# A change to a kernel

A Trainium2 kernel in Tile. Each change is traced through the code before it is run; then its result is given, and at the end why.

## The inputs

From the reference program:

~~~python
D_MODEL = 2048
BATCH = 1
SEQ = 512
DEPTH = 2
GRID_W = 64
CTX_LEN = 256
EPS = 1e-6
CHUNK = 128
A_WIDTH = D_MODEL // 2
A_GROUPS = 8
A_GROUP_DIM = A_WIDTH // A_GROUPS
B_HEADS = 8
B_QK_DIM = 64
B_V_DIM = 2 * B_QK_DIM
B_QK_WIDTH = B_HEADS * 2 * B_QK_DIM
B_WIDTH = B_HEADS * B_V_DIM
Q_BLOCK = 128
ROPE_BASE = 10000.0
C_WIDTH = D_MODEL
C_CONV_W = 31
C_PAD = (C_CONV_W - 1) // 2
A_U_END = A_WIDTH
A_V_END = A_U_END + A_WIDTH
A_G_END = A_V_END + A_WIDTH
B_Q_END = A_G_END + B_QK_WIDTH
B_K_END = B_Q_END + B_QK_WIDTH
B_V_END = B_K_END + B_WIDTH
EVEN_IN = B_V_END + B_WIDTH
EVEN_MIX = A_WIDTH + B_WIDTH
ODD_IN = 3 * C_WIDTH
N_EVEN = (DEPTH + 1) // 2
N_ODD = DEPTH // 2
kernel_name = "hybrid_gmlp_diffattn_conformer_prefix_dit"
_first_inputs = setup_inputs
~~~

The reference program's inputs, by name, type and shape:

~~~text
x: float32 [1, 512, 2048]
c: float32 [1, 2048]
ctx: float32 [1, 256, 2048]
c_ctx: float32 [2048]
e_norm_g: float32 [1, 2048]
e_ada_w: float32 [1, 2048, 6144]
e_ada_b: float32 [1, 6144]
e_w_in: float32 [1, 2048, 7168]
e_a_vnorm_g: float32 [1, 1024]
e_a_ws: float32 [1, 8, 128, 128]
e_a_bs: float32 [1, 8, 128]
e_b_qnorm_g: float32 [1, 64]
e_b_knorm_g: float32 [1, 64]
e_b_lambda: float32 [1, 4, 64]
e_b_onorm_g: float32 [1, 128]
e_w_out: float32 [1, 2048, 2048]
o_norm_g: float32 [1, 2048]
o_ada_w: float32 [1, 2048, 6144]
o_ada_b: float32 [1, 6144]
o_w_in: float32 [1, 2048, 6144]
o_dw_w: float32 [1, 31, 2048]
o_dw_b: float32 [1, 2048]
o_ln_g: float32 [1, 2048]
o_ln_b: float32 [1, 2048]
o_w_out: float32 [1, 2048, 2048]
~~~

## The kernel

This version passes the check below. Parts that the changes do not touch are left out, as marked.

~~~python
import math
from contextlib import ExitStack
import numpy as np
import concourse.bass as bass
import concourse.tile as tile
from concourse import mybir
from concourse.masks import make_identity
from concourse._compat import with_exitstack
F32 = mybir.dt.float32
F32R = mybir.dt.float32r
AF = mybir.ActivationFunctionType
ALU = mybir.AluOpType
AX = mybir.AxisListType
PSUM = bass.MemoryType.PSUM
DRAM = bass.MemoryType.DRAM
P = 128
D = 2048
KT = D // P
T = 512
NT = T // P
TC = 256
NTC = TC // P
TA = T + TC
GRID_W = 64
EPS = 1e-6
H = 8
DH = 64
AW = 1024
TAPS = 31
PAD = 15
C_U, C_AV, C_AG, C_Q, C_K, C_BV, C_BG = 0, 1024, 2048, 3072, 4096, 5120, 6144
W_AHEAD = 100
E_AHEAD = 600
F0 = 2
F1 = 3
FP = 24
LAMBDA_INIT = 0.8 - 0.6 * math.exp(-0.3 * 0)
@with_exitstack
def hybrid_layers_kernel(
    ctx: ExitStack,
    tc: tile.TileContext,
    x, c, cx, c_ctx, e_norm_g, e_ada_w, e_ada_b, e_w_in, e_a_vnorm_g, e_a_ws, e_a_bs,
    e_b_qnorm_g, e_b_knorm_g, e_b_lambda, e_b_onorm_g, e_w_out, o_norm_g, o_ada_w, o_ada_b,
    o_w_in, o_dw_w, o_dw_b, o_ln_g, o_ln_b, o_w_out, rope_cos, rope_sin, out,
):
    nc = tc.nc
    V, A, G, PE, SP = nc.vector, nc.scalar, nc.gpsimd, nc.tensor, nc.sync
    x, cx, out = x[0], cx[0], out[0]
    e_ada_w, e_w_in, e_w_out = e_ada_w[0], e_w_in[0], e_w_out[0]
    o_ada_w, o_w_in, o_w_out = o_ada_w[0], o_w_in[0], o_w_out[0]
    uid = [0]
    def nm(s):
        uid[0] += 1
        return f"{s}_{uid[0]}"
    def mm(o, l, r, start, stop):
        return PE.matmul(o, l, r, start=start, stop=stop)
    cp = ctx.enter_context(tc.tile_pool(name="cp", bufs=1))
    wp = ctx.enter_context(tc.tile_pool(name="wp", bufs=2))
    hp = ctx.enter_context(tc.tile_pool(name="hp", bufs=33))
    dr = ctx.enter_context(tc.tile_pool(name="dr", bufs=1, space=DRAM))
    def htile(s, dt=F32R):
        return hp.tile([P, T], dt, tag="h", name=nm(s))
    def dscr(shape, s):
        return dr.tile(shape, F32, name=s, tag=s)
    x1_s = dscr([KT, P, T], "x1_s")
    ug_s = dscr([8, P, T], "ug_s")
    q_s = dscr([H, 2, P, T], "q_s")
    k_s = dscr([H, 2, P, TA], "k_s")
    v_s = dscr([H, 2, TA, P], "v_s")
    y_s = dscr([2, KT, P, T], "y_s")
    def load_raw(W, r0, nk, c0, ncols):
        raw = wp.tile([P, nk, ncols], F32, tag="raw", bufs=3, name=nm("raw"))
        SP.dma_start(raw, W[r0 : r0 + nk * P, c0 : c0 + ncols].rearrange("(k p) n -> p k n", p=P))
        return raw
    def load_w(W, r0, nk, c0, ncols, lo_eng=None):
        with tc.high_priority(offset=W_AHEAD):
            raw = load_raw(W, r0, nk, c0, ncols)
            hi = wp.tile([P, nk, ncols], F32R, tag="whi", name=nm("whi"))
            lo = wp.tile([P, nk, ncols], F32R, tag="wlo", name=nm("wlo"))
            A.copy(hi, raw)
            (lo_eng or V).tensor_tensor(lo, raw, hi.bitcast(F32), op=ALU.subtract)
        return hi, lo
    def split(hi, lo, src, hi_eng=None):
        if hi_eng is V:
            V.tensor_copy(hi, src)
        else:
            A.copy(hi, src)
        V.tensor_tensor(lo, src, hi.bitcast(F32), op=ALU.subtract)
    def t_group(W, c0, mov, pool, tag, ntile=4, nk=4, lo_eng=None, hook=None, prologue=None):
        ncols = ntile * P
        ps = [pool.tile([P, T], F32, tag=tag, name=nm("tg")) for _ in range(ntile)]
        for gi in range(KT // nk):
            hi, lo = load_w(W, gi * nk * P, nk, c0, ncols, lo_eng)
            for j in range(ntile):
                for k in range(nk):
                    kt = gi * nk + k
                    mh, ml = mov[kt]
                    wh, wl = hi[:, k, j * P : (j + 1) * P], lo[:, k, j * P : (j + 1) * P]
                    mm(ps[j], wh, mh, kt == 0, False)
                    mm(ps[j], wl, mh, False, False)
# ... lines 101 to 103 left out
        return ps
    def t_half_steps(W, c0, mov, ps, lo_eng=None, hook=None, parts=((0, T),), after=None):
        ws = []
        for pi, (t0, t1) in enumerate(parts):
            for gi in range(2):
                if pi == 0:
                    ws.append(load_w(W, gi * 8 * P, 8, c0, 2 * P, lo_eng[gi] if isinstance(lo_eng, tuple) else lo_eng))
                hi, lo = ws[gi]
                for i in range(16):
                    j, k = i // 8, i % 8
                    kt = gi * 8 + k
                    mh, ml = mov[kt]
                    wh, wl = hi[:, k, j * P : (j + 1) * P], lo[:, k, j * P : (j + 1) * P]
                    o_ = ps[j][:, t0:t1]
                    mm(o_, wh, mh[:, t0:t1], kt == 0, False)
                    mm(o_, wl, mh[:, t0:t1], False, False)
                    mm(o_, wh, ml[:, t0:t1], False, kt == KT - 1)
                if hook and pi == 0:
                    hook(gi)
                yield
            if after:
                after(pi, t0, t1)
    def t_half(W, c0, mov, ps, *args):
        for _ in t_half_steps(W, c0, mov, ps, *args):
            pass
        return ps
    def m_granule(ps, stat, hi, lo, kts, k0):
        for b, (mov, t0) in enumerate(stat):
            for kt in kts:
                sh_, sl_ = mov[kt]
                k = kt - k0
                mm(ps[b], sh_[:, t0 : t0 + P], hi[:, k, :], kt == 0, False)
                mm(ps[b], sh_[:, t0 : t0 + P], lo[:, k, :], False, False)
                mm(ps[b], sl_[:, t0 : t0 + P], hi[:, k, :], False, kt == KT - 1)
    def m_block(W, c0, stat, pool, tag, hook=None):
        ps = [pool.tile([P, 512], F32, tag=tag, name=nm("mb")) for _ in stat]
        for gi in range(KT // 4):
            hi, lo = load_w(W, gi * 512, 4, c0, 512)
            m_granule(ps, stat, hi, lo, range(4 * gi, 4 * gi + 4), 4 * gi)
            if hook:
                hook(gi)
        return ps
    ident = cp.tile([P, P], F32, name="ident")
    make_identity(nc, ident)
    ones = cp.tile([P, P], F32, name="ones")
    V.memset(ones, 1.0)
    onesn = cp.tile([P, P], F32, name="onesn")
    V.memset(onesn, 1.0 / D)
    sel4 = cp.tile([P, 4], F32, name="sel4")
    V.tensor_copy(sel4, ident[:, 0:P:32])
    mhalf = cp.tile([P, 1], F32, name="mhalf")
    V.memset(mhalf, -0.5)
    def rstd_cols(dst, src, scale, tmp):
        n = dst.shape[1]
        V.tensor_scalar(tmp, src, scale, EPS, op0=ALU.mult, op1=ALU.add)
        G.tensor_tensor(dst, tmp, mhalf[:, 0:1].broadcast_to([P, n]), op=ALU.pow)
    def spread_cols(dst_ps, col, diag):
        n = col.shape[1]
        V.tensor_tensor(
            diag.rearrange("p (t q) -> p t q", q=P),
            ident.unsqueeze(1).broadcast_to([P, n, P]),
            col.unsqueeze(2).broadcast_to([P, n, P]),
            op=ALU.mult,
        )
        PE.matmul(dst_ps, ones, diag, start=True, stop=True)
    g1 = cp.tile([P, 96], F32, name="g1")
    g2 = cp.tile([P, 121], F32, name="g2")
    dwc = cp.tile([P, TAPS * KT], F32, name="dwc")
    cC, cCC, cEG, cEB = 0, 16, 32, 48
    cOG, cOB, cVG, cNG, cDB, cLG, cLB = 0, 16, 64, 72, 73, 89, 105
    e_b1 = cp.tile([P, KT], F32, name="e_b1")
    o_b1 = cp.tile([P, KT], F32, name="o_b1")
    gvh = cp.tile([P, 8], F32, name="gvh")
    gon = cp.tile([P, 1], F32, name="gon")
    gt1 = cp.tile([P, KT], F32, name="gt1")
    A2 = cp.tile([P, KT], F32, name="A2")
    sh2 = cp.tile([P, KT], F32, name="sh2")
    gt2 = cp.tile([P, KT], F32, name="gt2")
    sc_ = cp.tile([P, 2 * KT], F32, name="silu_c")
    lam = cp.tile([P, 1], F32, name="lam")
    nlam = cp.tile([P, 1], F32, name="nlam")
    ap_ = ctx.enter_context(tc.tile_pool(name="ap_", bufs=1))
    psM = ctx.enter_context(tc.tile_pool(name="psM", bufs=2, space=PSUM))
    p123 = ctx.enter_context(ExitStack())
    p12 = p123.enter_context(ExitStack())
    psA = p12.enter_context(tc.tile_pool(name="psA", bufs=6, space=PSUM))
    def zt(n=T):
        return psM.tile([P, n], F32, tag="m", name=nm("z"))
    p12a = p12.enter_context(ExitStack())
    rp = p12a.enter_context(tc.tile_pool(name="rp", bufs=1))
    hcp = p12a.enter_context(tc.tile_pool(name="hcp", bufs=18))
    tp = p12a.enter_context(tc.tile_pool(name="tp", bufs=2))
    def rows_view(v):
        n = 1
        for s in v.shape:
            n *= s
        names = [f"a{i}" for i in range(len(v.shape))]
        flat = v.rearrange(f"{' '.join(names)} -> ({' '.join(names)})") if len(names) > 1 else v
        return flat.rearrange("(r p) -> r p", p=P)
    rows1 = tp.tile([96, P], F32, tag="rows", name="rows1")
    for off, src in ((cC, c), (cCC, c_ctx), (cEG, e_norm_g), (cEB, e_ada_b)):
        rv = rows_view(src)
        SP.dma_start(rows1[off : off + rv.shape[0], :], rv)
    tpz = zt(96)
    PE.transpose(tpz, rows1, ident[:96, :96])
    V.tensor_copy(g1, tpz)
    S = rp.tile([P, KT, 32], F32, name="S")
    V.memset(S, 0.0)
    th = tp.tile([P, 2 * KT], F32, tag="small", name="th")
    A.activation(th, g1[:, cC : cC + 2 * KT], AF.Tanh, scale=0.5)
    V.scalar_tensor_tensor(sc_, th, 1.0, g1[:, cC : cC + 2 * KT], op0=ALU.add, op1=ALU.mult)
    V.tensor_scalar(sc_, sc_, 0.5, None, op0=ALU.mult)
    V.tensor_copy(S[:, :, 0:2], sc_.rearrange("p (v k) -> p k v", v=2))
    sel = rp.tile([P, 2], F32, name="sel")
    V.tensor_tensor(sel, ident[:, 0:2], ident[:, 32:34], op=ALU.add)
    V.tensor_tensor(sel, sel, ident[:, 64:66], op=ALU.add)
    V.tensor_tensor(sel, sel, ident[:, 96:98], op=ALU.add)
    V.tensor_scalar(e_b1, g1[:, cEB + KT : cEB + 2 * KT], 1.0, None, op0=ALU.add)
    xch = [[None] * 4 for _ in range(NT)]
    ssx = rp.tile([P, NT, 4], F32, name="ssx")
    ssc = rp.tile([P, NTC, 4], F32, name="ssc")
    for t in range(NT):
        for q in range(4):
# ... lines 227 to 229 left out
            junk = tp.tile([P, T], F32, tag="a", name=nm("junk"))
            A.activation(junk, xt, AF.Square, accum_out=ssx[:, t, q : q + 1])
    cch = [[None] * 4 for _ in range(NTC)]
    ada_ps = {}
    sets = [[2 * j, 2 * j + 1] for j in range(KT // 2)]
    def ada_load(j, q):
        k0, nk = sets[j][0], len(sets[j])
        nc_ = nk * P
        kq = 8 // nk
        if q >= KT // kq:
            return
        if q == KT // kq - 1:
            raw = ap_.tile([P, kq, 2 * nc_], F32, tag="acc", name=nm("raw"))
        else:
            raw = wp.tile([P, kq, 2 * nc_], F32, tag="raw", bufs=3, name=nm("raw"))
        for s, c0 in ((0, D), (1, 0)):
            last_ada[0] = SP.dma_start(
                raw[:, :, nc_ * s : nc_ * s + nc_],
                e_ada_w[q * kq * P : (q + 1) * kq * P, c0 + P * k0 : c0 + P * k0 + nc_].rearrange("(k p) n -> p k n", p=P),
            )
        if q == 0:
            ada_ps[j] = zt()
        for i in range(kq):
            g, kt = i % 4, q * kq + i
            PE.matmul(
                ada_ps[j][32 * g : 32 * g + 32, 0 : 2 * nc_], S[:, kt, :], raw[:, i, :],
                start=(kt < 4), stop=(kt >= KT - 4), skip_group_check=True,
            )
    last_ada = [None]
    rsx = rp.tile([P, NT], F32, name="rsx")
    rsc = rp.tile([P, NTC], F32, name="rsc")
    tmpx = rp.tile([P, NT], F32, name="tmpx")
    V.reduce_sum(tmpx, ssx, axis=AX.X)
    rstd_cols(rsx, tmpx, 1.0 / D, tmpx)
    diag = tp.tile([P, T], F32, tag="a", name="diagx")
    rbz = zt()
    spread_cols(rbz, rsx, diag)
    rb = rp.tile([P, T], F32, name="rb")
    V.tensor_copy(rb, rbz)
    def load_ctx():
        for t in range(NTC):
            for q in range(4):
                ct = hcp.tile([P, T], F32, tag="hc", name=nm("cx"))
                SP.dma_start(ct, cx[t * P : (t + 1) * P, q * 512 : (q + 1) * 512])
                cch[t][q] = ct
                junk = tp.tile([P, T], F32, tag="a", name=nm("junk"))
                A.activation(junk, ct, AF.Square, accum_out=ssc[:, t, q : q + 1])
        tmpc = rp.tile([P, NTC], F32, name="tmpc")
        V.reduce_sum(tmpc, ssc, axis=AX.X)
        rstd_cols(rsc, tmpc, 1.0 / D, tmpc)
        for q in range(4):
            for t in range(NTC):
                V.tensor_scalar(cch[t][q], cch[t][q], rsc[:, t : t + 1], None, op0=ALU.mult)
    xn = [None] * KT
    def make_xn(kt):
        z = psA.tile([P, T], F32, tag="m", name=nm("xz"))
        for t in range(NT):
            PE.transpose(z[:, t * P : (t + 1) * P], xch[t][kt // 4][:, (kt % 4) * P : (kt % 4 + 1) * P], ident)
        xn[kt] = htile("xn", F32)
        V.tensor_tensor(xn[kt], z, rb, op=ALU.mult)
    for kt in range(KT):
        make_xn(kt)
    hm = [None] * KT
    hcm = [None] * KT
    def make_h(kt, Acol, shcol):
        hf = tp.tile([P, T], F32, tag="c", name=nm("hf"))
        A.activation(hf, xn[kt], AF.Identity, bias=shcol[:, 0:1], scale=Acol[:, 0:1])
        hi, lo = htile("hhi"), htile("hlo")
        split(hi, lo, hf, V)
        hm[kt] = (hi, lo)
    def make_hc(kt, Acol, shcol):
        z = zt(TC)
        for t in range(NTC):
            PE.transpose(z[:, t * P : (t + 1) * P], cch[t][kt // 4][:, (kt % 4) * P : (kt % 4 + 1) * P], ident)
        hcf = tp.tile([P, TC], F32, tag="d", name=nm("hcf"))
        A.activation(hcf, z, AF.Identity, bias=shcol[:, 1:2], scale=Acol[:, 1:2])
        hc = hcp.tile([P, 2, TC], F32R, tag="hc", name=nm("hc"))
        split(hc[:, 0, :], hc[:, 1, :], hcf, V)
        hcm[kt] = (hc[:, 0, :], hc[:, 1, :])
    lat = lambda: [(hm, t * P) for t in range(NT)]
    both = lambda: [(hm, t * P) for t in range(NT)] + [(hcm, t * P) for t in range(NTC)]
    k0ps = [psA.tile([P, 512], F32, tag="m", name=nm("mb")) for _ in range(NT + NTC)]
    with tc.manual_schedule(engines={mybir.EngineType.PE, mybir.EngineType.SP}):
        wks = {0: load_w(e_w_in, 0, 4, C_K, 512)}
        for q in range(4):
            ada_load(0, q)
        work = []
        NS = len(sets)
        for j in range(NS):
            nk = len(sets[j])
            pc = tp.tile([P, T], F32, tag="b", name=nm("pc"))
            A.copy(pc[:, 0 : 2 * nk * P], ada_ps[j][:, 0 : 2 * nk * P])
            zc = zt(8)
            for i in range(2 * nk):
                PE.matmul(zc[:, 2 * i : 2 * i + 2], pc[:, i * P : (i + 1) * P], sel, start=True, stop=True)
            cols = []
            for i, kt in enumerate(sets[j]):
                Ac = tp.tile([P, 2], F32, tag="Ac", bufs=6, name=nm("Ac"))
                sh = tp.tile([P, 2], F32, tag="shc", bufs=6, name=nm("shc"))
                V.tensor_scalar(Ac, zc[:, 2 * i : 2 * i + 2], e_b1[:, kt : kt + 1], g1[:, cEG + kt : cEG + kt + 1], op0=ALU.add, op1=ALU.mult)
                V.tensor_scalar(sh, zc[:, 2 * (nk + i) : 2 * (nk + i) + 2], g1[:, cEB + kt : cEB + kt + 1], None, op0=ALU.add)
                cols.append((Ac, sh))
            for kt, (Ac, sh) in zip(sets[j], cols):
                make_h(kt, Ac, sh)
            hcs = [lambda kt=kt, c=c: make_hc(kt, *c) for kt, c in zip(sets[j], cols)]
            mg = lambda b, st, kt: m_granule([k0ps[b]], [st], *wks[kt // 4], (kt,), 4 * (kt // 4))
            lats = [lambda b=b, kt=kt: mg(b, lat()[b], kt) for kt in sets[j] for b in range(NT)]
            ctxs = [lambda b=b, kt=kt: mg(NT + b, (hcm, b * P), kt) for kt in sets[j] for b in range(NTC)]
            if j == 0:
                work += lats
                now = hcs + ctxs
            elif j == NS - 1:
                now = lats + hcs + ctxs
            else:
                now = hcs[:1] + lats[:2] + hcs[1:] + lats[2:] + ctxs
            for q in range(4):
                if j + 1 < NS:
                    ada_load(j + 1, q)
                    if j == 0 and q == 3:
                        load_ctx()
                    if q == 2 and sets[j][-1] % 4 == 3 and sets[j][-1] < KT - 1:
                        wks[sets[j][-1] // 4 + 1] = load_w(e_w_in, (sets[j][-1] + 1) * P, 4, C_K, 512)
                n = (0, 3, 3, 2)[q] if j == 0 else 3 + q % 2
                if j and q == 3:
                    work += now
                for f in work[:n]:
                    f()
                del work[:n]
# ... lines 358 to 361 left out
    with tc.issue_after(last_ada[0].ins):
        cos_t = tp.tile([P, NT, DH], F32, tag="a", name="cos_t")
        sin_t = tp.tile([P, NT, DH], F32, tag="b", name="sin_t")
# ... lines 365 to 367 left out
        for i, gsrc in enumerate((e_b_qnorm_g, e_b_knorm_g)):
            gb = rp.tile([P, DH], F32, name=f"gb{i}")
# ... lines 370 to 372 left out
            gr = rp.tile([P, DH], F32, name=f"gr{i}")
# ... lines 374 to 377 left out
            CG = rp.tile([P, NT, DH], F32, name=f"CG{i}")
            SG = rp.tile([P, NT, DH], F32, name=f"SG{i}")
            V.tensor_tensor(CG, cos_t, gb.unsqueeze(1).broadcast_to([P, NT, DH]), op=ALU.mult)
            V.tensor_tensor(SG, sin_t, gr.unsqueeze(1).broadcast_to([P, NT, DH]), op=ALU.mult)
            gains.append(gb)
            CGs.append(CG)
            SGs.append(SG)
    ada_jobs = []
    for W, c0, kind in ((e_ada_w, 2 * D, 0), (o_ada_w, D, 1), (o_ada_w, 0, 2), (o_ada_w, 2 * D, 3)):
        for jt in range(KT):
            ada_jobs.append((W, c0, kind, jt))
    ada_state = {"i": 0, "acc": None}
    def ada_step(zalloc, n=1):
        for _ in range(n):
            if ada_state["i"] >= len(ada_jobs):
                return
            W, c0, kind, jt = ada_jobs[ada_state["i"]]
            ada_state["i"] += 1
            raw = load_raw(W, jt * P, 1, c0, D)[:, 0, :]
            if jt == 0:
                ada_state["acc"] = ap_.tile([P, D], F32, tag="acc", name=nm("acc"))
# ... lines 399 to 401 left out
            if jt == KT - 1:
                acc = ada_state["acc"]
                z = zalloc(T)
                for g in range(4):
                    PE.matmul(
                        z[32 * g : 32 * g + 32, :], ones[:, 0:32], acc[:, g * T : (g + 1) * T],
                        start=True, stop=True, skip_group_check=True,
                    )
                A.copy(acc[:, 0:T], z)
                z = zalloc(KT)
                for i in range(4):
                    PE.matmul(z[:, 4 * i : 4 * i + 4], acc[:, i * P : (i + 1) * P], sel4, start=True, stop=True)
                z = z.rearrange("p (i g) -> p g i", g=4)
                v4 = lambda a: a.rearrange("p (g i) -> p g i", i=4)
# ... lines 416 to 420 left out
                elif kind == 2:
                    V.tensor_tensor(v4(sh2), z, v4(g2[:, cOB : cOB + KT]), op=ALU.add)
                else:
                    V.tensor_tensor(v4(gt2), z, v4(g2[:, cOB + 2 * KT : cOB + 3 * KT]), op=ALU.add)
                    V.tensor_scalar(gt2, gt2, 0.25, None, op0=ALU.mult)
    def qk_post(ps, which, tt, half, tok0, dst, rope):
        sq = tp.tile([P, 512], F32, tag="a", name=nm("sq"))
        A.activation(sq, ps, AF.Square)
        ms = tp.tile([P, 8], F32, tag="ms", bufs=4, name=nm("ms"))
        rs = tp.tile([P, 8], F32, tag="rs", bufs=4, name=nm("rs"))
        V.reduce_sum(ms, sq.rearrange("p (g d) -> p g d", d=DH), axis=AX.X)
        rstd_cols(rs, ms, 1.0 / DH, ms)
        tn = tp.tile([P, 512], F32, tag="b", name=nm("tn"))
        g3 = lambda a: a.rearrange("p (g d) -> p g d", d=DH)
        V.tensor_tensor(g3(tn), g3(ps), rs.unsqueeze(2).broadcast_to([P, 8, DH]), op=ALU.mult)
        r = tp.tile([P, 512], F32, tag="c", name=nm("rot"))
        if rope:
            CG, SG = CGs[which], SGs[which]
            g5 = lambda a: a.rearrange("p (g a b d) -> p (g a) b d", g=8, a=2, b=2)
            s5 = SG[:, tt, :].rearrange("p (a b d) -> p a b d", a=2, b=2)
            t5 = lambda a, b: a.rearrange("p (g a b d) -> p g a b d", g=8, a=2, b=2)[:, :, :, b, :]
            for b in range(2):
                V.tensor_tensor(
                    t5(r, b), t5(tn, 1 - b),
                    s5[:, :, b, :].unsqueeze(1).broadcast_to([P, 8, 2, 16]),
                    op=ALU.mult,
                )
            V.tensor_tensor(g3(tn), g3(tn), CG[:, tt, :].unsqueeze(1).broadcast_to([P, 8, DH]), op=ALU.mult)
            V.tensor_tensor(r, r, tn, op=ALU.add)
        else:
            V.tensor_tensor(g3(r), g3(tn), gains[which].unsqueeze(1).broadcast_to([P, 8, DH]), op=ALU.mult)
        z = zt()
        for i in range(4):
            PE.transpose(z[:, i * P : (i + 1) * P], r[:, i * P : (i + 1) * P], ident)
        hi = tp.tile([P, 4, P], F32R, tag="hi", name=nm("qkhi"))
        lo = tp.tile([P, 4, P], F32R, tag="lo", name=nm("qklo"))
        split(hi, lo, z.rearrange("p (a b) -> p a b", b=P))
        for s, tl in ((0, hi), (1, lo)):
            SP.dma_start(
                dst[4 * half : 4 * half + 4, s, :, tok0 : tok0 + P].rearrange("h p t -> p h t"), tl.bitcast(F32)
            )
    def v_post(ps, half, tok0):
        hi = tp.tile([P, 4, P], F32R, tag="hi", name=nm("vhi"))
        lo = tp.tile([P, 4, P], F32R, tag="lo", name=nm("vlo"))
        split(hi, lo, ps.rearrange("p (a b) -> p a b", b=P))
        for s, tl in ((0, hi), (1, lo)):
            SP.dma_start(
                v_s[4 * half : 4 * half + 4, s, tok0 : tok0 + P, :].rearrange("h t d -> t h d"), tl.bitcast(F32)
            )
    def k_done(ps, half):
        for b in range(NT + NTC):
            qk_post(ps[b], 1, b, half, b * P, k_s, b < NT)
    def v_done(ps, half):
        for b in range(NT + NTC):
            v_post(ps[b], half, b * P)
    def q_done(ps, half):
        for b in range(NT):
            qk_post(ps[b], 0, b, half, b * P, q_s, True)
    hook = lambda gi: ada_step(zt, 1)
    hook2 = lambda gi: ada_step(zt, 2)
    k_done(k0ps, 0)
    ps = m_block(e_w_in, C_BV, both(), psA, "m", hook)
    v_done(ps, 0)
    with tc.issue_after(last_ada[0].ins):
        rows2 = tp.tile([121, P], F32, tag="rows", name="rows2")
        for off, src in ((cOG, o_norm_g), (cOB, o_ada_b), (cVG, e_a_vnorm_g), (cNG, e_b_onorm_g), (cDB, o_dw_b), (cLG, o_ln_g), (cLB, o_ln_b)):
            rv = rows_view(src)
            SP.dma_start(rows2[off : off + rv.shape[0], :], rv)
        tpz2 = zt(121)
        PE.transpose(tpz2, rows2, ident[:121, :121])
        V.tensor_copy(g2, tpz2)
        dwz = zt(TAPS * KT)
        dwv = o_dw_w.rearrange("l t (k p) -> (l t k) p", p=P)
        for i in range(4):
            r = tp.tile([124, P], F32, tag="rows", name=nm("dwr"))
            SP.dma_start(r, dwv[i * 124 : (i + 1) * 124, :])
            PE.transpose(dwz[:, i * 124 : (i + 1) * 124], r, ident[:124, :124])
        V.tensor_scalar(dwc, dwz, 0.5, None, op0=ALU.mult)
        V.tensor_scalar(o_b1, g2[:, cOB + KT : cOB + 2 * KT], 1.0, None, op0=ALU.add)
        V.tensor_scalar(gvh, g2[:, cVG : cVG + 8], 0.5, None, op0=ALU.mult)
        V.tensor_scalar(gon, g2[:, cNG : cNG + 1], 0.5 * (1.0 - LAMBDA_INIT), None, op0=ALU.mult)
        lv = tp.tile([P, 4, DH], F32, tag="a", name="lv")
        SP.dma_start(lv, e_b_lambda[0].partition_broadcast(P))
        lp = tp.tile([P, 2, DH], F32, tag="b", name="lp")
        ls = tp.tile([P, 2], F32, tag="small", name="ls")
        lv4 = lv.rearrange("p (a b) d -> p a b d", b=2)
        V.tensor_tensor(lp, lv4[:, :, 0, :], lv4[:, :, 1, :], op=ALU.mult)
        V.reduce_sum(ls, lp, axis=AX.X)
        le = tp.tile([P, 2], F32, tag="small", name="le")
        A.activation(le, ls, AF.Exp)
        V.tensor_tensor(lam, le[:, 0:1], le[:, 1:2], op=ALU.subtract)
        V.tensor_scalar(lam, lam, LAMBDA_INIT, None, op0=ALU.add)
# ... lines 513 to 522 left out
    bp = p12b.enter_context(tc.tile_pool(name="bp", bufs=2))
    c2 = p12b.enter_context(tc.tile_pool(name="c2", bufs=1))
    bsb = c2.tile([P, 8, P], F32, name="bsb")
    SP.dma_start(bsb, e_a_bs[0].partition_broadcast(P))
    V.tensor_scalar(bsb, bsb, 0.5, None, op0=ALU.mult)
    wsh = c2.tile([P, 8, P], F32R, name="wsh")
    wsl = c2.tile([P, 8, P], F32R, name="wsl")
    wsr = bp.tile([P, 8, P], F32, tag="wv", bufs=9, name="wsr")
    SP.dma_start(wsr, e_a_ws[0].rearrange("g q p -> q g p"))
    def spatial_weights(hb):
        z = zt()
        for i in range(4):
            PE.transpose(z[:, i * P : (i + 1) * P], wsr[:, 4 * hb + i, :], ident)
        sl = slice(4 * hb, 4 * hb + 4)
        split(wsh[:, sl, :], wsl[:, sl, :], z.rearrange("p (a b) -> p a b", b=P))
    avt = [bp.tile([P, AW], F32, tag="wv", bufs=9, name=nm("avt")) for _ in range(NT)]
    ssv = c2.tile([P, NT, 2], F32, name="ssv")
    rsv = c2.tile([P, NT], F32, name="rsv")
    for hb in range(2):
        ps = m_block(e_w_in, C_AV + 512 * hb, lat(), psA, "m", hook2)
        for t in range(NT):
            av_ = avt[t][:, 512 * hb : 512 * hb + 512]
            A.activation(av_, ps[t], AF.Gelu)
            junk = bp.tile([P, 512], F32, tag="mx", name=nm("junk"))
            A.activation(junk, av_, AF.Square, accum_out=ssv[:, t, hb : hb + 1])
        spatial_weights(hb)
    vn = []
    for t in range(NT):
        hi = bp.tile([P, AW], F32R, tag="wv", bufs=9, name=nm("vnh"))
# ... lines 552 to 554 left out
        lo = bp.tile([P, AW], F32R, tag="wv", bufs=9, name=nm("vnl"))
        A.activation(hi, avt[t], AF.Copy, scale=rsv[:, t : t + 1])
        V.scalar_tensor_tensor(lo, avt[t], rsv[:, t : t + 1], hi.bitcast(F32), op0=ALU.mult, op1=ALU.subtract)
        vn.append((hi, lo))
    for ug in range(2):
        ps = t_group(e_w_in, C_U + 512 * ug, hm, psA, "m", hook=hook2)
        for j in range(4):
            g = 4 * ug + j
            gu = bp.tile([P, T], F32, tag="gu", bufs=3, name=nm("gu"))
            A.activation(gu, ps[j], AF.Gelu)
            z = zt()
            for n in range(NT):
                o_ = z[:, n * P : (n + 1) * P]
                vh, vl = vn[n][0][:, g * P : (g + 1) * P], vn[n][1][:, g * P : (g + 1) * P]
                mm(o_, vh, wsh[:, g, :], True, False)
                mm(o_, vh, wsl[:, g, :], False, False)
                mm(o_, vl, wsh[:, g, :], False, True)
            mx = bp.tile([P, T], F32, tag="mx", name=nm("mx"))
            V.scalar_tensor_tensor(
                mx.rearrange("p (n q) -> p n q", q=P), z.rearrange("p (n q) -> p n q", q=P), gvh[:, g : g + 1],
                bsb[:, g, :].unsqueeze(1).broadcast_to([P, NT, P]), op0=ALU.mult, op1=ALU.add,
            )
            V.tensor_tensor(mx, mx, gu, op=ALU.mult)
            SP.dma_start(ug_s[g], mx)
    p12.close()
    p3 = p123.enter_context(ExitStack())
    psS = p3.enter_context(tc.tile_pool(name="psS", bufs=1, space=PSUM))
    psT = p3.enter_context(tc.tile_pool(name="psT", bufs=2, space=PSUM))
    psO = p3.enter_context(tc.tile_pool(name="psO", bufs=1, space=PSUM))
    at = p3.enter_context(tc.tile_pool(name="at", bufs=2))
    def zt3(n=T):
        return psT.tile([P, n], F32, tag="t", name=nm("t3"))
    sbg = {}
    ym = [None] * KT
    def y_out(kt, a, b):
# ... lines 590 to 593 left out
        else:
            yh = at.tile([P, T], F32R, tag="yh", bufs=1, name=nm("yh"))
            yl = at.tile([P, T], F32R, tag="yl", bufs=1, name=nm("yl"))
        if b is None:
            b = at.tile([P, T], F32, tag="ugl", bufs=1, name=nm("ugl"))
            SP.dma_start(b, ug_s[kt])
        V.tensor_tensor(a, a, b, op=ALU.mult)
# ... lines 601 to 604 left out
    def y_load(kt):
        yh, yl = htile("yh"), htile("yl")
        SP.dma_start(yh.bitcast(F32), y_s[0][kt])
        SP.dma_start(yl.bitcast(F32), y_s[1][kt])
        ym[kt] = (yh, yl)
    ps0 = [None, None]
    def fill_stream():
        jobs = []
        for i in range(4):
            jobs += [("bg", i, e_w_in, C_BG + 256 * i), ("ag", i, e_w_in, C_AG + 256 * i)]
        jobs.append(("y", 0, e_w_out, 0))
        grans = [(n, gi) for n in range(9) for gi in range(2)]
        def load(n, gi):
            return load_w(jobs[n][2], gi * 8 * P, 8, jobs[n][3], 2 * P, G)
        nxt = load(0, 0)
        for x, (n, gi) in enumerate(grans):
            kind, i = jobs[n][:2]
            w, nxt = nxt, (load(*grans[x + 1]) if x + 1 < len(grans) else None)
            if gi == 0:
                ps = ps0 if kind == "y" else [None, None]
# ... lines 625 to 633 left out
            for j, k in seq:
                kt = 8 * gi + k
                if ps[j] is None:
                    ps[j] = psM.tile([P, T], F32, tag="m", name=nm("fm"))
# ... lines 638 to 644 left out
                if kt == KT - 1 and kind != "y":
                    th = at.tile([P, T], F32, tag="th", bufs=1, name=nm("th"))
                    A.activation(th, ps[j], AF.Tanh, scale=0.5)
                    if kind == "bg":
                        sg = at.tile([P, T], F32, tag="sbg", bufs=2, name=nm("sbg"))
# ... lines 650 to 657 left out
    def fill(n):
        while n > 0 and not held:
            r = next(fs, None)
            if r != "more":
                held.append(r)
            n -= 1
    KQ, VV, S0, OT, PP = {}, {}, {}, {}, {}
    def load_kq(h):
        kk = at.tile([P, 2, TA], F32R, tag="kk", bufs=2, name=nm("kk"))
        qq = at.tile([P, 4, T], F32R, tag="qq", bufs=2, name=nm("qq"))
        for s in range(2):
            ds_ = slice(DH * s, DH * s + DH)
            SP.dma_start(kk[ds_].bitcast(F32), k_s[h, s].rearrange("(m d) t -> d m t", d=DH))
        for s in range(2):
            ds_ = slice(DH * s, DH * s + DH)
            SP.dma_start(qq[ds_].bitcast(F32), q_s[h].rearrange("s (m d) t -> d (s m) t", d=DH))
        KQ[h] = ([kk[:, m, :] for m in range(2)], [[qq[:, 2 * s + m, :] for s in range(2)] for m in range(2)])
    def load_v(h):
        vv = at.tile([P, 12, P], F32R, tag="vv", bufs=1, name=nm("vv"))
        SP.dma_start(vv.bitcast(F32), v_s[h].rearrange("s (k p) d -> p (s k) d", p=P))
        VV[h] = (vv[:, 0:6], vv[:, 6:12])
    EX = {}
    def scores(h, qt):
        KK, QQ = KQ[h]
        if qt == 0:
            S0[h] = at.tile([P, NT], F32, tag="s0", name=nm("s0"))
        Sx = psS.tile([P, 2, TA], F32, tag="s", name=nm("S"))
# ... lines 685 to 688 left out
        mx = at.tile([P, 2], F32, tag="mx", name=nm("mx"))
# ... lines 690 to 692 left out
    def weights(h, qt):
        Sx, mx = EX[h, qt]
        s0 = S0[h]
        s1 = at.tile([P, 1], F32, tag="s1", name=nm("s1"))
        e = [None, None]
        for m in (1, 0):
            e[m] = at.tile([P, TA], F32, tag=f"e{m}", bufs=2 if m == 0 else 1, name=nm("e"))
            A.activation(e[m], Sx[:, m, :], AF.Exp, bias=mx[:, m : m + 1],
                         accum_out=s0[:, qt : qt + 1] if m == 0 else s1)
        w1 = at.tile([P, 1], F32, tag="w1", name=nm("w1"))
# ... lines 703 to 706 left out
    def turn(h, qt):
        e = EX.pop((h, qt))
        if qt % 2 == 0:
            PP[h, qt // 2] = tuple(at.tile([P, 6, 2 * P], F32R, tag=t, bufs=1, name=nm(t)) for t in ("ph", "pl"))
        ph, pl = PP[h, qt // 2]
        us = slice((qt % 2) * P, (qt % 2 + 1) * P)
        for k0, nk in ((0, 4), (4, 2)):
            z = zt3(nk * P)
            for k in range(nk):
                PE.transpose(z[:, k * P : (k + 1) * P], e[:, (k0 + k) * P : (k0 + k + 1) * P], ident)
            split(ph[:, k0 : k0 + nk, us], pl[:, k0 : k0 + nk, us], z.rearrange("p (k q) -> p k q", q=P))
    def values(h, pair):
        if pair == 0:
            OT[h] = psO.tile([P, T], F32, tag="o", name=nm("oT"))
        oT = OT[h]
        ph, pl = PP.pop((h, pair))
        vh, vl = VV[h]
        ps_ = slice(pair * 2 * P, (pair + 1) * 2 * P)
        for k in range(6):
            mm(oT[:, ps_], vh[:, k, :], ph[:, k, :], k == 0, False)
            mm(oT[:, ps_], vh[:, k, :], pl[:, k, :], False, False)
            mm(oT[:, ps_], vl[:, k, :], ph[:, k, :], False, k == 5)
    def head_sums(h):
        oT = OT.pop(h)
        sq = at.tile([P, T], F32, tag="sq", bufs=1, name=nm("sq"))
        A.activation(sq, oT, AF.Square)
        yb = at.tile([P, T], F32, tag="yb", bufs=1, name=nm("yb"))
        V.scalar_tensor_tensor(yb, oT, gon[:, 0:1], sbg.pop(h), op0=ALU.mult, op1=ALU.mult)
        def head_norm():
# ... lines 736 to 739 left out
            r0 = at.tile([P, NT], F32, tag="r0", name=nm("r0"))
            rr = at.tile([P, NT], F32, tag="rr", name=nm("rr"))
# ... lines 742 to 746 left out
            def head_out():
                diag = at.tile([P, T], F32, tag="sq", bufs=1, name=nm("dg"))
                z = zt3()
                spread_cols(z, rr, diag)
                y_out(8 + h, yb, z)
# ... lines 752 to 793 left out
    psA = ctx.enter_context(tc.tile_pool(name="psA4", bufs=6, space=PSUM))
    rs4 = ctx.enter_context(tc.tile_pool(name="rs4", bufs=16))
    sg4 = ctx.enter_context(tc.tile_pool(name="sg4", bufs=12))
    t4 = ctx.enter_context(tc.tile_pool(name="t4", bufs=2))
    def z4(n=T):
        return psM.tile([P, n], F32, tag="m", name=nm("z4"))
    def mt():
        return psA.tile([P, T], F32, tag="m", name=nm("m4"))
    def tt(s, tag, bufs=1, n=T):
        return t4.tile([P, n], F32, tag=tag, bufs=bufs, name=nm(s))
    def token_rstd(acc, t0, t1, scale):
        n = (t1 - t0) // P
        z = z4(n)
        for t in range(n):
            PE.matmul(z[:, t : t + 1], acc[:, t0 + t * P : t0 + (t + 1) * P], ones[:, 0:1], start=True, stop=True)
        r = tt("r", "r", 2, n)
        rstd_cols(r, z, scale, r)
        dg = tt("dg", "b", 1, t1 - t0)
        z = z4(t1 - t0)
        spread_cols(z, r, dg)
        return z
    x1, xTs = [], []
    qacc = tt("qacc", "qacc")
    def x_tiles(og):
        xg = []
        for t in range(NT):
            xt = sg4.tile([P, 2 * P], F32, tag="sg", name=nm("xg"))
            SP.dma_start(xt, x[t * P : (t + 1) * P, 256 * og : 256 * og + 256])
            xg.append(xt)
        for j in range(2):
# ... lines 824 to 826 left out
            xr = sg4.tile([P, T], F32, tag="sg", name=nm("xr"))
            A.copy(xr, z)
            xTs.append(xr)
            x1.append(rs4.tile([P, T], F32, tag="res", name=nm("x1")))
    def x1_done(i, ps, t0, t1):
        ts_ = slice(t0, t1)
        V.scalar_tensor_tensor(x1[i][:, ts_], ps[:, ts_], gt1[:, i : i + 1], xTs[i][:, ts_], op0=ALU.mult, op1=ALU.add)
        SP.dma_start(x1_s[i][:, ts_], x1[i][:, ts_])
        if i == 0:
            A.activation(qacc[:, ts_], x1[i][:, ts_], AF.Square)
        else:
            sq = tt("sq", "sq")
            A.activation(sq[:, ts_], x1[i][:, ts_], AF.Square)
            V.tensor_tensor(qacc[:, ts_], qacc[:, ts_], sq[:, ts_], op=ALU.add)
        A.activation(x1[i][:, ts_], x1[i][:, ts_], AF.Copy, scale=A2[:, i : i + 1])
# ... lines 842 to 859 left out
    HALVES = ((0, 256), (256, 512))
    ada4 = lambda gi: ada_step(z4, 1)
    def first_x1(gi):
        if gi == 0:
            x_tiles(0)
            for j in range(2):
                x1_done(j, ps0[j], 0, T)
        ada4(gi)
# ... lines 868 to 876 left out
    def last_x1(pi, t0, t1):
        with tc.high_priority(offset=300):
            for j in range(2):
                x1_done(14 + j, ps[j], t0, t1)
        if pi == 0:
            make_h2(t0, t1)
# ... lines 883 to 885 left out
    zs = [None] * KT
    macc = tt("macc", "qacc")
    def ab_group(gi):
# ... lines 889 to 893 left out
        for j in range(4):
            a_ = sg4.tile([P, T], F32, tag="sg", name=nm("a"))
            A.copy(a_, ps[j])
            aa.append(a_)
        ps = t_group(o_w_in, D + 512 * gi, h2, psA, "m", lo_eng=G)
        ys = []
        for j in range(4):
            y2 = sg4.tile([P, T + 2 * PAD], F32, tag="sg", name=nm("y2"))
# ... lines 902 to 908 left out
    def conv(i, y2):
        z = z4()
        w = lambda t: dwc[:, t * KT + i : t * KT + i + 1]
        V.tensor_scalar(z, y2[:, 0:T], w(0), g2[:, cDB + i : cDB + i + 1], op0=ALU.mult, op1=ALU.add)
        zi = rs4.tile([P, T], F32, tag="res", name=nm("z"))
        for t in range(1, TAPS):
            V.scalar_tensor_tensor(zi if t == TAPS - 1 else z, y2[:, t : t + T], w(t), z, op0=ALU.mult, op1=ALU.add)
        if i == 0:
            G.tensor_copy(macc, zi)
        else:
            G.tensor_tensor(macc, macc, zi, op=ALU.add)
        zs[i] = zi
    sgs = [None] * KT
    def g_group(gi, hook=None):
        ps = t_group(o_w_in, 2 * D + 512 * gi, h2, psA, "m", lo_eng=G, hook=hook)
        with tc.high_priority(offset=E_AHEAD):
            for j in range(4):
                sg = sg4.tile([P, T], F32, tag="sg", name=nm("sg"))
                A.activation(sg, ps[j], AF.Tanh, scale=0.5)
                V.scalar_tensor_tensor(sg, sg, 1.0, ps[j], op0=ALU.add, op1=ALU.mult)
                sgs[4 * gi + j] = sg
    ys = ab_group(0)
    for gi in range(4):
        nxt = ab_group(gi + 1) if gi < 3 else g_group(0)
        for j in range(4):
            conv(4 * gi + j, ys[j])
        ys = nxt
    vacc = tt("vacc", "qacc")
    def ln_chain():
        mb = z4()
        PE.matmul(mb, onesn, macc, start=True, stop=True)
        for i in range(KT):
            V.tensor_tensor(zs[i], zs[i], mb, op=ALU.subtract)
            if i == 0:
                A.activation(vacc, zs[i], AF.Square)
            else:
                sq = tt("sq", "a", 2)
                A.activation(sq, zs[i], AF.Square)
                V.tensor_tensor(vacc, vacc, sq, op=ALU.add)
            if i % 4 == 3:
                yield
        rb3 = token_rstd(vacc, 0, T, 1.0 / D)
        for i in range(KT):
            V.tensor_tensor(zs[i], zs[i], rb3, op=ALU.mult)
            A.activation(zs[i], zs[i], AF.Identity, bias=g2[:, cLB + i : cLB + i + 1], scale=g2[:, cLG + i : cLG + i + 1])
            th = tt("th", "a", 2)
            A.activation(th, zs[i], AF.Tanh, scale=0.5)
            V.scalar_tensor_tensor(zs[i], th, 1.0, zs[i], op0=ALU.add, op1=ALU.mult)
            if i % 4 == 3:
                yield
    chain = ln_chain()
    for gi in range(1, 4):
# ... lines 961 to 964 left out
    for i in range(KT):
        V.tensor_tensor(zs[i], zs[i], sgs[i], op=ALU.mult)
        hi, lo = htile("y2h"), htile("y2l")
        split(hi, lo, zs[i])
        y2m.append((hi, lo))
    for og in range(4):
        ps = t_group(o_w_out, 512 * og, y2m, psA, "m", lo_eng=G)
        for j in range(4):
            i = 4 * og + j
            xr = tt("xr", "a", 2)
            SP.dma_start(xr, x1_s[i])
            V.scalar_tensor_tensor(xr, ps[j], gt2[:, i : i + 1], xr, op0=ALU.mult, op1=ALU.add)
            z = z4()
            for t in range(NT):
                PE.transpose(z[:, t * P : (t + 1) * P], xr[:, t * P : (t + 1) * P], ident)
            ot = sg4.tile([P, T], F32, tag="sg", name=nm("ot"))
            A.copy(ot, z)
# ... lines 982 to 984 left out
def rope_tables():
    ax = DH // 2
    inv = (np.float32(10000.0) ** (-np.arange(0, ax, 2, dtype=np.float32) / np.float32(ax))).astype(np.float32)
    pos = np.arange(T)
    row = (pos // GRID_W).astype(np.float32)
    col = (pos % GRID_W).astype(np.float32)
    ar, ac = row[:, None] * inv[None, :], col[:, None] * inv[None, :]
    ang = np.concatenate([ar, ar, ac, ac], axis=-1)
    sign = np.where((np.arange(DH) // 16) % 2 == 0, -1.0, 1.0).astype(np.float32)
    return np.cos(ang).astype(np.float32), (np.sin(ang) * sign[None, :]).astype(np.float32)
_INS = ['x', 'c', 'ctx', 'c_ctx', 'e_norm_g', 'e_ada_w', 'e_ada_b', 'e_w_in', 'e_a_vnorm_g', 'e_a_ws', 'e_a_bs',
        'e_b_qnorm_g', 'e_b_knorm_g', 'e_b_lambda', 'e_b_onorm_g', 'e_w_out', 'o_norm_g', 'o_ada_w', 'o_ada_b',
        'o_w_in', 'o_dw_w', 'o_dw_b', 'o_ln_g', 'o_ln_b', 'o_w_out']
_OUTS = [((1, 512, 2048), 'float32')]
def kernel(**inputs):
# ... lines 1000 to 1006 left out
    for name, a in vals:
        arrays[f"in_{name}_dram"] = a
        args.append(nc.dram_tensor(f"in_{name}_dram", a.shape, mybir.dt.from_np(a.dtype), kind="ExternalInput").ap())
    for i, (shape, dtype) in enumerate(_OUTS):
        dt = mybir.dt.from_np(np.dtype(dtype))
        args.append(nc.dram_tensor(f"out_{i}_dram", shape, dt, kind="ExternalOutput").ap())
# ... lines 1013 to 1018 left out
~~~

## The check

Each version is built for the chip and then run in the instruction-level simulator with its race detector on. The run must end, and the outputs must be finite and agree with the reference within bounds. A version can fail by a data race, a semaphore race, a deadlock, NaN or inf, wrong values, a read of memory that it has not written, or a refusal by the build. The simulator fills memory that was never written with NaN and refuses most reads of bytes that still belong to an earlier tile. Tile gives a tile its slot at its first write; tiles of one tag take their slots in the order in which the code first writes them, while other ready work may be reordered; a deadlock over slots is found when the kernel is built.

## Change 1, to the kernel above

~~~diff
--- before.py
+++ after.py
@@ -68,13 +68,13 @@
     k_s = dscr([H, 2, P, TA], "k_s")
     v_s = dscr([H, 2, TA, P], "v_s")
     y_s = dscr([2, KT, P, T], "y_s")
-    def load_raw(W, r0, nk, c0, ncols):
-        raw = wp.tile([P, nk, ncols], F32, tag="raw", bufs=3, name=nm("raw"))
+    def load_raw(W, r0, nk, c0, ncols, pool=None):
+        raw = (pool or wp).tile([P, nk, ncols], F32, tag="raw", bufs=1 if pool else 3, name=nm("raw"))
         SP.dma_start(raw, W[r0 : r0 + nk * P, c0 : c0 + ncols].rearrange("(k p) n -> p k n", p=P))
         return raw
-    def load_w(W, r0, nk, c0, ncols, lo_eng=None):
+    def load_w(W, r0, nk, c0, ncols, lo_eng=None, pool=None):
         with tc.high_priority(offset=W_AHEAD):
-            raw = load_raw(W, r0, nk, c0, ncols)
+            raw = load_raw(W, r0, nk, c0, ncols, pool)
             hi = wp.tile([P, nk, ncols], F32R, tag="whi", name=nm("whi"))
             lo = wp.tile([P, nk, ncols], F32R, tag="wlo", name=nm("wlo"))
             A.copy(hi, raw)
@@ -193,6 +193,7 @@
     rp = p12a.enter_context(tc.tile_pool(name="rp", bufs=1))
     hcp = p12a.enter_context(tc.tile_pool(name="hcp", bufs=18))
     tp = p12a.enter_context(tc.tile_pool(name="tp", bufs=2))
+    w0 = p12a.enter_context(tc.tile_pool(name="w0", bufs=1))
     def rows_view(v):
         n = 1
         for s in v.shape:
@@ -214,10 +215,6 @@
     V.scalar_tensor_tensor(sc_, th, 1.0, g1[:, cC : cC + 2 * KT], op0=ALU.add, op1=ALU.mult)
     V.tensor_scalar(sc_, sc_, 0.5, None, op0=ALU.mult)
     V.tensor_copy(S[:, :, 0:2], sc_.rearrange("p (v k) -> p k v", v=2))
-    sel = rp.tile([P, 2], F32, name="sel")
-    V.tensor_tensor(sel, ident[:, 0:2], ident[:, 32:34], op=ALU.add)
-    V.tensor_tensor(sel, sel, ident[:, 64:66], op=ALU.add)
-    V.tensor_tensor(sel, sel, ident[:, 96:98], op=ALU.add)
     V.tensor_scalar(e_b1, g1[:, cEB + KT : cEB + 2 * KT], 1.0, None, op0=ALU.add)
     xch = [[None] * 4 for _ in range(NT)]
     ssx = rp.tile([P, NT, 4], F32, name="ssx")
@@ -264,7 +261,7 @@
     diag = tp.tile([P, T], F32, tag="a", name="diagx")
     rbz = zt()
     spread_cols(rbz, rsx, diag)
-    rb = rp.tile([P, T], F32, name="rb")
+    rb = tp.tile([P, T], F32, tag="hl", bufs=3, name="rb")
     V.tensor_copy(rb, rbz)
     def load_ctx():
         for t in range(NTC):
@@ -301,7 +298,7 @@
         z = zt(TC)
         for t in range(NTC):
             PE.transpose(z[:, t * P : (t + 1) * P], cch[t][kt // 4][:, (kt % 4) * P : (kt % 4 + 1) * P], ident)
-        hcf = tp.tile([P, TC], F32, tag="d", name=nm("hcf"))
+        hcf = tp.tile([P, TC], F32, tag="c", name=nm("hcf"))
         A.activation(hcf, z, AF.Identity, bias=shcol[:, 1:2], scale=Acol[:, 1:2])
         hc = hcp.tile([P, 2, TC], F32R, tag="hc", name=nm("hc"))
         split(hc[:, 0, :], hc[:, 1, :], hcf, V)
@@ -310,7 +307,7 @@
     both = lambda: [(hm, t * P) for t in range(NT)] + [(hcm, t * P) for t in range(NTC)]
     k0ps = [psA.tile([P, 512], F32, tag="m", name=nm("mb")) for _ in range(NT + NTC)]
     with tc.manual_schedule(engines={mybir.EngineType.PE, mybir.EngineType.SP}):
-        wks = {0: load_w(e_w_in, 0, 4, C_K, 512)}
+        wks = {0: load_w(e_w_in, 0, 4, C_K, 512, pool=w0)}
         for q in range(4):
             ada_load(0, q)
         work = []
@@ -319,9 +316,12 @@
             nk = len(sets[j])
             pc = tp.tile([P, T], F32, tag="b", name=nm("pc"))
             A.copy(pc[:, 0 : 2 * nk * P], ada_ps[j][:, 0 : 2 * nk * P])
-            zc = zt(8)
+            zq = zt(2 * nk * P)
             for i in range(2 * nk):
-                PE.matmul(zc[:, 2 * i : 2 * i + 2], pc[:, i * P : (i + 1) * P], sel, start=True, stop=True)
+                PE.transpose(zq[:, i * P : (i + 1) * P], pc[:, i * P : (i + 1) * P], ident)
+            zc = tp.tile([P, 2 * nk, 2], F32, tag="zc", name=nm("zc"))
+            V.reduce_sum(zc, zq.rearrange("p (i g r) -> p i r g", g=4, r=32)[:, :, 0:2, :], axis=AX.X)
+            zc = zc.rearrange("p i v -> p (i v)")
             cols = []
             for i, kt in enumerate(sets[j]):
                 Ac = tp.tile([P, 2], F32, tag="Ac", bufs=6, name=nm("Ac"))
@@ -348,7 +348,7 @@
                     if j == 0 and q == 3:
                         load_ctx()
                     if q == 2 and sets[j][-1] % 4 == 3 and sets[j][-1] < KT - 1:
-                        wks[sets[j][-1] // 4 + 1] = load_w(e_w_in, (sets[j][-1] + 1) * P, 4, C_K, 512)
+                        wks[sets[j][-1] // 4 + 1] = load_w(e_w_in, (sets[j][-1] + 1) * P, 4, C_K, 512, pool=w0)
                 n = (0, 3, 3, 2)[q] if j == 0 else 3 + q % 2
                 if j and q == 3:
                     work += now
@@ -452,16 +452,16 @@
         z = zt()
         for i in range(4):
             PE.transpose(z[:, i * P : (i + 1) * P], r[:, i * P : (i + 1) * P], ident)
-        hi = tp.tile([P, 4, P], F32R, tag="hi", name=nm("qkhi"))
-        lo = tp.tile([P, 4, P], F32R, tag="lo", name=nm("qklo"))
+        hi = tp.tile([P, 4, P], F32R, tag="hl", bufs=3, name=nm("qkhi"))
+        lo = tp.tile([P, 4, P], F32R, tag="hl", bufs=3, name=nm("qklo"))
         split(hi, lo, z.rearrange("p (a b) -> p a b", b=P))
         for s, tl in ((0, hi), (1, lo)):
             SP.dma_start(
                 dst[4 * half : 4 * half + 4, s, :, tok0 : tok0 + P].rearrange("h p t -> p h t"), tl.bitcast(F32)
             )
     def v_post(ps, half, tok0):
-        hi = tp.tile([P, 4, P], F32R, tag="hi", name=nm("vhi"))
-        lo = tp.tile([P, 4, P], F32R, tag="lo", name=nm("vlo"))
+        hi = tp.tile([P, 4, P], F32R, tag="hl", bufs=3, name=nm("vhi"))
+        lo = tp.tile([P, 4, P], F32R, tag="hl", bufs=3, name=nm("vlo"))
         split(hi, lo, ps.rearrange("p (a b) -> p a b", b=P))
         for s, tl in ((0, hi), (1, lo)):
             SP.dma_start(
@@ -569,12 +569,12 @@
                 mm(o_, vh, wsh[:, g, :], True, False)
                 mm(o_, vh, wsl[:, g, :], False, False)
                 mm(o_, vl, wsh[:, g, :], False, True)
+            z3 = z.rearrange("p (n q) -> p n q", q=P)
+            V.scalar_tensor_tensor(
+                z3, z3, gvh[:, g : g + 1], bsb[:, g, :].unsqueeze(1).broadcast_to([P, NT, P]), op0=ALU.mult, op1=ALU.add,
+            )
             mx = bp.tile([P, T], F32, tag="mx", name=nm("mx"))
-            V.scalar_tensor_tensor(
-                mx.rearrange("p (n q) -> p n q", q=P), z.rearrange("p (n q) -> p n q", q=P), gvh[:, g : g + 1],
-                bsb[:, g, :].unsqueeze(1).broadcast_to([P, NT, P]), op0=ALU.mult, op1=ALU.add,
-            )
-            V.tensor_tensor(mx, mx, gu, op=ALU.mult)
+            V.tensor_tensor(mx, z, gu, op=ALU.mult)
             SP.dma_start(ug_s[g], mx)
     p12.close()
     p3 = p123.enter_context(ExitStack())
@@ -937,21 +937,23 @@
     def ln_chain():
         mb = z4()
         PE.matmul(mb, onesn, macc, start=True, stop=True)
+        vp = z4()
         for i in range(KT):
             V.tensor_tensor(zs[i], zs[i], mb, op=ALU.subtract)
             if i == 0:
-                A.activation(vacc, zs[i], AF.Square)
+                A.activation(vp, zs[i], AF.Square)
             else:
                 sq = tt("sq", "a", 2)
                 A.activation(sq, zs[i], AF.Square)
-                V.tensor_tensor(vacc, vacc, sq, op=ALU.add)
+                V.tensor_tensor(vacc if i == KT - 1 else vp, vp, sq, op=ALU.add)
             if i % 4 == 3:
                 yield
+        yield
         rb3 = token_rstd(vacc, 0, T, 1.0 / D)
         for i in range(KT):
             V.tensor_tensor(zs[i], zs[i], rb3, op=ALU.mult)
             A.activation(zs[i], zs[i], AF.Identity, bias=g2[:, cLB + i : cLB + i + 1], scale=g2[:, cLG + i : cLG + i + 1])
-            th = tt("th", "a", 2)
+            th = z4()
             A.activation(th, zs[i], AF.Tanh, scale=0.5)
             V.scalar_tensor_tensor(zs[i], th, 1.0, zs[i], op0=ALU.add, op1=ALU.mult)
             if i % 4 == 3:
~~~

### Trace

1. Hunks in order:
 - `load_raw` and `load_w` take an optional pool; with one, tag "raw" has `bufs=1`.
 - New SBUF pool `w0` in `p12a`.
 - `sel` removed.
 - `rb` moves from `rp` to `tp` tag "hl", 3 slots.
 - `hcf` moves from tag "d" to tag "c".
 - The K-weight loads use `w0`.
 - Four matmuls against `sel` become four transposes into `zq` (psM, 512 columns), plus a `reduce_sum` into SBUF `zc`.
 - `hi`/`lo` of `qk_post` and `v_post` share "hl".
 - The `ug` loop works in place in PSUM `z`.
 - `ln_chain`: accumulator `vp` in psM, one more `yield`, `th` in psM.

2. SBUF space, in bytes per partition, while `p12a` is open. cp: 4964. wp: raw 3×8192, whi and wlo 2×8192 each, 57344. hp: 33×2048 = 67584. ap_: 8192. rp: S 2048, small statistics 144, gb and gr 1024, CG and SG 4096, 7312. hcp: 18×2048 = 36864. tp: rows 1024, small 256, a/b/c 12288, Ac/shc 96, ms/rs 256, hl 6144, zc 64, 20128. w0: 8192. Sum: 210580. Rounding small tiles to 32 bytes adds about 500, giving about 211100. The Trainium skill's SBUF page gives about 208 KiB usable, 212992. About 1.9 KB remains. Net growth is 8192 + 64 − 2048 (hi/lo) − 2048 (rb) − 2048 (d) − 8, about 2.1 KB. The `xt` allocation is in left-out lines 227 to 229; hp's 33 slots match 16 `xt` plus 16 `xn`, but that is not printed. The printed sum fits, narrowly.

3. Can the single `w0` slot stall SP forever? Loads occur before j=0 and at j=1, 3, 5, q=2 (`sets[j][-1]` = 3, 7, 11). Load 1 waits for `A.copy(hi, raw)` and the subtract of load 0, which need only the first whi/wlo slots. Load 2 waits for load 1's copies, in the second slots. Load 3 at j=5 waits for load 2's copies, which need `wks[0]` released, meaning the granules of kt 0..3. Those belong to j=0 and 1. From j=2 each iteration runs 3+4+3+4 = 14 items, and a set makes 8+2+4 = 14, so the lag is about one set. The granules stand on PE well before j=5, and their ada loads precede on SP. No cycle. The ada raws keep their ring of three to themselves. Lines 358 to 361 are left out.

4. Does the new reduction equal the old one? `ada_ps[j]` is written at partitions 32g..32g+31 from `S[:, kt, :]`, 32 columns of which 2 are nonzero and 30 are memset zero, so all 128 partitions are written. `pc` is copied over 2·2·128 = 512 columns. Transpose i puts `pc[32g+r, 128i+p]` at `zq[p, 128i+32g+r]`. With g=4, r=32, i is inferred as 4; the view is [P, 4, 32, 4], cut to [P, 4, 2, 4]. The X sum runs over g, with output [P, 4, 2] matching `zc`. Old `sel` column v had ones at 32g+v, the same sum. Flattening gives column 2i+v, which `zc[:, 2 * i : 2 * i + 2]` and `2 * (nk + i)` read, the last being 6..7. At j=7 the shapes are unchanged.

5. Are the four transposes in one bank a hazard? Each clears bits over the bank but leaves other columns' data, and nothing accumulates there. `zq` takes the ring position of the old `zc` in psM, and is released by one reduce instead of the later scalar ops. `ada_ps[j+1]` and the `make_hc` tiles follow in the same order.

6. `hf` and `hcf` now share two "c" slots. Example: `hf` of j=1 is first written before any leftover `hcf` of j=0. That `hcf` waits for `hf` to be split into hhi/hlo. Do those slots exist? At kt, 2·kt hm tiles and 15−kt xn tiles remain once `hf` has read `xn[kt]`; adding two at kt=15 gives 32 of 33. So `hf` always drains without a later PE instruction. In reverse, `hf` waits for `hcf`, whose transposes stand earlier on PE. Its hc slot: 18 minus 8 cch leaves 10; the eleventh (kt=10) needs cch of q=0, last read by kt=3. That drains.

7. "hl" ring: `rb` is slot 0, last read on a printed line by `make_xn(15)`. Then hi0, lo0, hi1 use three slots and lo1 waits for hi0's store. That store depends only on hi0, and hi0 is also read by `V.tensor_tensor(lo, ...)` for lo0, which has its slot. hi2 waits for lo0's store. No wait points forward. Tile dtypes differ but sizes are all 2048 bytes.

8. `V.scalar_tensor_tensor(z3, z3, ...)`: one tensor input in PSUM, `bsb` and the pointer scalar in SBUF, fp32 output to PSUM. Input and output coincide exactly, so no shifted overlap. The multiply then reads `z` from PSUM and `gu` from SBUF. Both are within the skill's PSUM rule of one VectorE tensor input and 4-byte writes. The final `z` reader precedes its release.

9. `ln_chain` first half: `mb` and `vp` hold both psM slots for 16 trips. Does anything between yields need a third? `g_group` takes `ps` from psA, and its sg tiles from sg4; the convs' `z4` tiles come earlier. i=0: ScalarE writes all of `vp`. i=7: `vp` + `sq` into `vp`. i=15: the sum goes to `vacc`, its first write. `vacc` shares the one "qacc" slot with `macc`, whose last reader is the `mb` matmul, done before any subtract. Each V op has one PSUM input. After i=15 both psM slots are free.

10. Second half: `token_rstd` takes z(n), then the returned z, which is `rb3`, held for 16 trips. th0 takes z(n)'s slot, free after `rstd_cols`' first op; th1 waits for th0's `scalar_tensor_tensor`, which is before it. The output loop's `z4` is traced after. `th` is fp32, written by ScalarE and read by VectorE as the only PSUM input; its same-bank accesses are ordered by Tile's dependencies.

11. Does the extra yield drop a tail? There were 8 yields, now 9. Three groups with 4 hook calls each would give 12 resumptions, but the driver, lines 961 to 964, is left out; the printed lines show no fixed count.

12. Names: `sel` has no other printed reader, `w0` is not rebound, and `pool=None` keeps the old path. Nothing found fails. The riskiest access is `vp` and `th` in a two-slot PSUM ring already holding `mb` or `rb3`; `g_group` drawing from psA and the last `vp` read into `vacc` close it. Remaining doubt is the thin SBUF margin and the unseen chain driver. The forecast is a pass.

Verdict before the run: it passes the check (chance of passing: 84 in 100).

### Result

The version passed the check. It also gave the right result on a Trainium2 chip.

## Why change 1 passed

A near version was refused by the build:

~~~text
ValueError: Not enough space for pool "at" with 71.375 kb per partition, max_allocated=0 in MemoryType.SB. There was 64.84375 kb per partition left
  Pool allocated at kernel.py:583
  line 1015, in kernel: hybrid_layers_kernel(tc, *args)
~~~

From that version to this one:

~~~diff
--- before.py
+++ after.py
@@ -69,11 +69,11 @@
     v_s = dscr([H, 2, TA, P], "v_s")
     y_s = dscr([2, KT, P, T], "y_s")
-    def load_raw(W, r0, nk, c0, ncols):
-        raw = wp.tile([P, nk, ncols], F32, tag="raw", bufs=4, name=nm("raw"))
+    def load_raw(W, r0, nk, c0, ncols, pool=None):
+        raw = (pool or wp).tile([P, nk, ncols], F32, tag="raw", bufs=1 if pool else 3, name=nm("raw"))
         SP.dma_start(raw, W[r0 : r0 + nk * P, c0 : c0 + ncols].rearrange("(k p) n -> p k n", p=P))
         return raw
-    def load_w(W, r0, nk, c0, ncols, lo_eng=None):
+    def load_w(W, r0, nk, c0, ncols, lo_eng=None, pool=None):
         with tc.high_priority(offset=W_AHEAD):
-            raw = load_raw(W, r0, nk, c0, ncols)
+            raw = load_raw(W, r0, nk, c0, ncols, pool)
             hi = wp.tile([P, nk, ncols], F32R, tag="whi", name=nm("whi"))
             lo = wp.tile([P, nk, ncols], F32R, tag="wlo", name=nm("wlo"))
@@ -194,4 +194,5 @@
     hcp = p12a.enter_context(tc.tile_pool(name="hcp", bufs=18))
     tp = p12a.enter_context(tc.tile_pool(name="tp", bufs=2))
+    w0 = p12a.enter_context(tc.tile_pool(name="w0", bufs=1))
     def rows_view(v):
         n = 1
@@ -238,5 +239,5 @@
             raw = ap_.tile([P, kq, 2 * nc_], F32, tag="acc", name=nm("raw"))
         else:
-            raw = wp.tile([P, kq, 2 * nc_], F32, tag="raw", bufs=4, name=nm("raw"))
+            raw = wp.tile([P, kq, 2 * nc_], F32, tag="raw", bufs=3, name=nm("raw"))
         for s, c0 in ((0, D), (1, 0)):
             last_ada[0] = SP.dma_start(
@@ -307,5 +308,5 @@
     k0ps = [psA.tile([P, 512], F32, tag="m", name=nm("mb")) for _ in range(NT + NTC)]
     with tc.manual_schedule(engines={mybir.EngineType.PE, mybir.EngineType.SP}):
-        wks = {0: load_w(e_w_in, 0, 4, C_K, 512)}
+        wks = {0: load_w(e_w_in, 0, 4, C_K, 512, pool=w0)}
         for q in range(4):
             ada_load(0, q)
@@ -348,5 +349,5 @@
                         load_ctx()
                     if q == 2 and sets[j][-1] % 4 == 3 and sets[j][-1] < KT - 1:
-                        wks[sets[j][-1] // 4 + 1] = load_w(e_w_in, (sets[j][-1] + 1) * P, 4, C_K, 512)
+                        wks[sets[j][-1] // 4 + 1] = load_w(e_w_in, (sets[j][-1] + 1) * P, 4, C_K, 512, pool=w0)
                 n = (0, 3, 3, 2)[q] if j == 0 else 3 + q % 2
                 if j and q == 3:
~~~

The place most easily broken is SBUF space, and not only while `p12a` is open. The build reserves a pool when it is opened. `wp` stays open for the whole kernel, so each "raw" slot also counts when `at` opens.

The near version gave "raw" `bufs=4` in `wp`. The message says `at` needs 71.375 kb with 64.84375 kb left, a shortfall of 6.53125 kb. One "raw" slot is 4·512·4 = 8192 bytes, 8 kb.

This version writes `bufs=1 if pool else 3`, and `ada_load` keeps `bufs=3`. That leaves 72.84375 kb for an unchanged `at`, 1.46875 kb to spare. The extra weight buffer sits in `w0`, opened by `p12a.enter_context`. `p12a` is nested in `p12`, and `p12.close()` stands before `at` is opened, so `w0` costs nothing there. While `p12a` is open the printed tiles total 210580 bytes, against the roughly 208 KiB the Trainium skill's SBUF page calls usable.

The single `w0` slot cannot stall: each reload needs only the previous load's `A.copy` and subtract, and those need at most the weight slots of two loads earlier, whose granules come earlier on TensorE. In `ln_chain`, `mb` and `vp` fill the two psM slots, while `g_group` draws on psA.

The trace in hindsight. Steps 2 and 3 carry the forecast. Recounted: 210580 bytes; growth 8256 − 6152 = 2104; 14 items per set; 32 of 33 hp slots at kt=15. The result settles the narrow SBUF margin and the unseen chain driver.

The gap: space was summed only while `p12a` is open. The pool that refused the near version was `at`, and no step asked why the extra raw buffer belongs in `w0` and not in `wp`. Steps 3 and 11 touch left-out lines, as does step 2 for `xt`, and all three say so.

To carry over. When a change adds a buffer, total SBUF at every later pool opening during which the buffer's pool is still open, not only where it is used. A slot in a kernel-long pool such as `wp` also counts against `at`; one in a pool closed earlier does not.
